# A change to a kernel

A Trainium2 kernel in raw Bass. Each change is traced through the code before it is run; then its result is given, and at the end why.

## The inputs

From the reference program:

~~~python
D_MODEL = 1024
BATCH = 1
SEQ = 512
DEPTH = 2
DEC_BATCH = 8
DEC_SEQ = 16
PAST_LEN = 256
CHUNK = 64
Q_BLOCK = 128
N_EVEN = (DEPTH + 1) // 2
N_ODD = DEPTH // 2
ALPHA = (2 * DEPTH) ** 0.25
BETA = (8 * DEPTH) ** -0.25
EPS = 1e-5
NEG_INF = -1e30
MLA_HEADS = 8
Q_LORA = 256
KV_LORA = 128
MLA_NOPE_DIM = 64
MLA_ROPE_DIM = 32
MLA_QK_DIM = MLA_NOPE_DIM + MLA_ROPE_DIM
MLA_V_DIM = 64
MLA_ROPE_THETA = 10000.0
MLA_W = MLA_HEADS * MLA_V_DIM
DIFF_HEADS = 4
DIFF_HD = 64
DIFF_ROT = DIFF_HD // 4
ROPE_THETA = 500000.0
DIFF_W = DIFF_HEADS * 2 * DIFF_HD
SB_HEADS = 16
SB_HD = 64
SB_W = SB_HEADS * SB_HD
EVEN_SECTIONS = (Q_LORA, KV_LORA, MLA_ROPE_DIM, MLA_W, DIFF_W, DIFF_W, DIFF_W, DIFF_W)
EVEN_IN = Q_LORA + KV_LORA + MLA_ROPE_DIM + MLA_W + 4 * DIFF_W
EVEN_OUT = MLA_W + DIFF_W
DV_START = Q_LORA + KV_LORA + MLA_ROPE_DIM + MLA_W + 2 * DIFF_W
kernel_name = 'hybrid_stream_mla_diff_stickbreak_step'
~~~

The reference program's inputs, by name, type and shape:

~~~text
x_prompt: float32 [1, 512, 1024]
x_sample: float32 [8, 16, 1024]
cache_mla_ckv: float32 [1, 8, 256, 128]
cache_mla_krope: float32 [1, 8, 256, 32]
cache_diff_k: float32 [1, 8, 256, 4, 2, 64]
cache_diff_v: float32 [1, 8, 256, 4, 128]
cache_sb_k: float32 [1, 8, 256, 16, 64]
cache_sb_v: float32 [1, 8, 256, 16, 64]
w_in_even: float32 [1, 1024, 2976]
q_norm_g: float32 [1, 256]
w_uq: float32 [1, 256, 768]
kv_norm_g: float32 [1, 128]
w_uk: float32 [1, 128, 8, 64]
w_uv: float32 [1, 128, 8, 64]
diff_lambda_q: float32 [1, 2, 64]
diff_lambda_k: float32 [1, 2, 64]
diff_subln_g: float32 [1, 128]
w_out_even: float32 [1, 1024, 1024]
ln_even_g: float32 [1, 1024]
ln_even_b: float32 [1, 1024]
w_in_odd: float32 [1, 1024, 4096]
w_out_odd: float32 [1, 1024, 1024]
ln_odd_g: float32 [1, 1024]
ln_odd_b: float32 [1, 1024]
~~~

## The kernel

This version passes the check below. Parts that the changes do not touch are left out, as marked.

~~~python
from contextlib import ExitStack
import math
import numpy as np
import concourse.bass as bass
from concourse import mybir
F32 = mybir.dt.float32
BF16 = mybir.dt.bfloat16
ALU = mybir.AluOpType
ACT = mybir.ActivationFunctionType
AX_X = mybir.AxisListType.X
P = 128
D = 1024
KD = D // P
SEQ, STREAMS, NEW, PAST = 512, 8, 16, 256
PT_TILES = SEQ // P
TILES = PT_TILES + 1
S_TILE = PT_TILES
TOK = TILES * P
CKV_SLOTS = 2
STAGES = 3
F32R = mybir.dt.float32r
MASKS = 2 * P + NEW
SMALL = 13
ALPHA = 4 ** 0.25
EPS = 1e-5
MH, NOPE, ROT, MV = 8, 64, 32, 64
QK = NOPE + ROT
QL, KVL = 256, 128
SEC_A = QL + KVL + ROT
DH, HD, DROT = 4, 64, 16
MLA_W = MH * MV
DIFF_W = DH * 2 * HD
LAM_INIT = 0.8 - 0.6 * math.exp(-0.3 * 0)
MLA_SCALE = QK ** -0.5
HEAD_SCALE = HD ** -0.5
GROUPS, GH = 4, 4
GW = GH * HD
DIFF_ROWS = DH * 2 * NEW
QUAD = 2 * NEW
def softmax_pipeline(steps, fills, behind, after):
    jobs, later = [], {}
    samples = [j for j, s in enumerate(steps) if s[0] in ("MS", "DS")]
    def weighted(s):
        return [("turn", s)] + ([("turn2", s)] if s[0] == "M" else [])
    for i, now in enumerate(steps):
        jobs.append(("score", now))
        if i >= 3:
            s = steps[i - 3]
            jobs.append(("value", s))
            for turns_on, job in after(s):
                later.setdefault(i + turns_on, []).append(job)
        if i >= 2:
            jobs += weighted(steps[i - 2])
        jobs.append(("exp", now))
        jobs += later.pop(i, [])
        for bundle in fills.get(i, []):
            jobs += bundle
        for j in samples:
            if i == max([j - 2, 0] + [k for k in samples if k < j]):
                jobs += [("cacheT",) + steps[j] + (k,) for k in range(2)] if steps[j][0] == "DS" else [("cacheT",) + steps[j]]
        jobs.append(("weigh", now))
        for bundle in behind.get(i, []):
            jobs += bundle
    return jobs
COST = {"k": 2.9, "v": 2.9, "q": 3.5, "g": 3.5, "out": 2.8, "kT": 0.25, "xT": 0.5}
def cost(bundle):
    return sum(COST.get(job[0], 0.0) for job in bundle)
def share(bundles, room):
    total, out, i, spent = sum(map(cost, bundles)), [], 0, 0.0
    for k in range(len(room)):
        want, turn = total * sum(room[:k + 1]) / sum(room), []
        while i < len(bundles) and (k == len(room) - 1 or spent + cost(bundles[i]) / 2 <= want):
            spent += cost(bundles[i])
            turn.append(bundles[i])
            i += 1
        out.append(turn)
    return out
ROOM = {"3": 0.8, "0": 1.3, "S": 1.0, "2": 0.8, "1": 1.1}
def stick_pipeline(steps, fills, after):
    jobs, later = [], {}
    samples = [j for j, s in enumerate(steps) if s[0] == "BS"]
    for i, now in enumerate(steps):
        fill = fills[i]
        jobs.append(("score", now))
        for bundle in fill[:1]:
# ... lines 86 to 91 left out
        for bundle in fill[1:]:
# ... lines 93 to 106 left out
def mingle(prompt, samples):
    n = len(prompt) // len(samples)
    return [s for i, one in enumerate(samples) for s in prompt[i * n:(i + 1) * n] + [one]]
HALF = 256
QUARTERS = 4
SECTIONS = [name + i for name in ("A", "dv", "dk", "dq", "G", "gd") for i in "01"]
# ... lines 113 to 115 left out
SECTIONS += ["out100", "out110", "out101", "out111"]
def convert(*sections):
    return [("cvt", QUARTERS * SECTIONS.index(s) + k) for s in sections for k in range(QUARTERS)]
def beside(bundles, conversions):
    n = len(bundles)
    return [b + conversions[len(conversions) * i // n:len(conversions) * (i + 1) // n] for i, b in enumerate(bundles)]
def flat_jobs(bundles):
    return [job for bundle in bundles for job in bundle]
def out_blocks(job):
    _, layer, part, t, h = job
    return (range(0, 6 if layer else 4), range(6 if layer else 4, 8), range(0, 8))[part]
def last_part(schedule, layer, t, h):
    return 2 if ("out", layer, 2, t, h) in schedule else 1
def make_schedule():
    tiles = range(TILES)
    first, second = convert("A0"), convert("A1")
    def layer0(t):
        return [("xT", 0, t, 0), ("xT", 0, t, 1)]
    jobs = layer0(0) + first + [("A", 0, 0)] + layer0(1)
# ... lines 135 to 155 left out
    for kind, half, order, coming in (("dk", 0, tiles, "dk1"), ("dk", 1, tiles, "dq0"), ("dq", 0, queries, "dq1"), ("dq", 1, queries, "G0"),
                                      ("G", 0, tiles, "G1"), ("G", 1, tiles, "gd0"), ("gd", 0, gates, "gd1"), ("gd", 1, gates, "out000")):
# ... lines 158 to 162 left out
    fills = {i: [] for i in range(len(steps))}
    for i, bundle in zip(turns, work):
        fills[i].append(bundle)
        if bundle[0][0] in ("dk", "dq"):
            fills[i + 1].append([(bundle[0][0] + "T",) + bundle[0][1:]])
        if bundle[0][0] == "gd" and bundle[0][2] == 1:
            fills[i].append([("mcvt", bundle[0][1])])
    fills[0].insert(0, [("qa", 0), ("qa", 1)])
    fills[24].append([("clear",)])
    fills[25].append([("qblocks",)])
    second = convert("out010")
    fills[39].append([("gate", 3)])
    fills[40].append([("gate", 2)])
    fills[43] += [[("ogT", 3, 1)]]
    fills[44] += [[("ogT", 2, 1)]]
    fills[46] += [[("gate", 1)]]
    behind = {43: [[("out", 0, 0, 0, 0)], second[:1]], 44: [[("out", 0, 0, 1, 0)], second[1:2]],
              45: [[("out", 0, 0, S_TILE, 0)], second[2:]], 46: [[("out", 0, 2, 3, 0)]]}
    def after(s):
        if s[0] == "DS":
            return [(1, ("dsT", s[1]))]
        if s[0] == "D":
            return [(1, ("post", s[1])), (2, ("norm", s[1]))] if s[2] == DH - 1 else []
        return [(1, ("om",))] if s == ("MS", STREAMS - 1) else []
    jobs += softmax_pipeline(steps, fills, behind, after)
    last_sample, light, last = steps[-3:]
    jobs[-1:] = [("turn", light), ("weigh", last), ("value", last_sample), ("ogT", 1, 1), ("value", light), ("dsT", STREAMS - 1)]
    jobs += [("turn", last), ("od",), ("value", last)]
    jobs += [("post", S_TILE), ("norm", S_TILE), ("gate", S_TILE), ("post", 0), ("out", 0, 2, 2, 0), ("ogT", S_TILE, 1)]
    right = convert("out001")
    jobs += [("norm", 0), ("gate", 0), ("out", 0, 1, 1, 0), ("ogT", 0, 1)] + right[:3]
    jobs += [("out", 0, 1, S_TILE, 0), ("stats", 0, 2, 0), ("stats", 0, 1, 0), ("out", 0, 1, 0, 0)] + right[3:]
    right = convert("out011")
    jobs += right[:2] + [("stats", 0, S_TILE, 0), ("stats", 0, 0, 0)] + right[2:]
    def finish(t):
        return [("out", 0, 2, t, 1), ("ln", 0, t), ("shift", 0, t)]
    def layer1(t):
        return [("xT", 1, t, 0), ("xT", 1, t, 1)]
    coming = convert("k0")
    jobs += finish(0) + finish(1) + layer1(0) + finish(2) + layer1(1) + finish(3) + coming[:1] + layer1(2) + coming[1:] + finish(S_TILE)
    def project(g):
        if g:
            keys = [[("k", g, 0)]] + [[("k", g, t), ("kT", g, t - 1)] for t in tiles[1:]]
        else:
            keys = [[("k", g, 0)] + layer1(3), [("k", g, 1), ("kT", g, 0)],
                    [("k", g, 2), ("kT", g, 1)], [("k", g, 3), ("kT", g, 2)]]
        fill = beside(keys, convert(f"v{g}"))
        after_keys, after_values = ("g", "q") if g + 1 < GROUPS else ("q", "g")
        values = [[("v", g, t)] for t in tiles]
        if g:
            values[0] += [("kT", g, S_TILE)]
            fill += beside(values, convert(f"{after_keys}{g}"))
        else:
            fill += [values[0], [("kT", g, 3)] + layer1(S_TILE) + values[1], [("k", g, S_TILE)]]
# ... lines 217 to 222 left out
        for bundle, job in zip(gates[1:], (("sig", g, 0), ("silu", g, 0), ("sig", g, 1))):
# ... lines 224 to 227 left out
    steps, fills = [], []
# ... lines 229 to 245 left out
    before, first, last = steps[-3:]
# ... lines 247 to 249 left out
    jobs += [("value", first)] + operand[1:2] + [("out", 1, 1, 1, 0), ("value", last), ("otile", 0)] + operand[2:]
# ... lines 251 to 254 left out
SLOTS = {"pair0": (0, 1), "pair1": (2, 3), "turn0": (4,), "turn1": (5,), "value0": (6,), "proj0": (7,),
         "score0": (0,), "score1": (1,), "turn2": (2,), "proj1": (3,)}
SHARED = ("turn0", "turn1", "value0", "proj0")
PLAIN = {"other": SHARED + ("score0", "score1", "turn2", "proj1")}
PAIRED = {"score": ("pair0", "pair1"), "other": SHARED}
RING_OF = {"score": "score"}
# ... lines 261 to 279 left out
    for i, job in enumerate(schedule):
# ... lines 281 to 295 left out
def turn_blocks(step):
    if step[0] in ("M", "D"):
        return [(j * P, P) for j in range(step[1] + 1)]
    if step[0] == "B":
        return [(j * P, P) for j in range(step[2] + 1)]
    return [(0, P), (P, P), (PAST, NEW)]
def width(step):
    a, n = turn_blocks(step)[-1]
    return a + n
def trunk_kernel(nc, a, out):
# ... lines 306 to 312 left out
    def sem(name):
        return ctx.enter_context(nc.semaphore(name))
    def alloc(stack, name, shape, dt=F32):
        return stack.enter_context(nc.sbuf_tensor(name, [P] + shape, dt))
    with ctx:
        def sb(name, shape, dt=F32):
            return alloc(ctx, name, shape, dt)
# ... lines 320 to 335 left out
        coef = sb("coef", [8, 3])
# ... lines 337 to 358 left out
        g_sub = alloc(l0, "g_sub", [2 * HD])
# ... lines 360 to 368 left out
        ss = alloc(l0, "ss", [3, 10])
# ... lines 370 to 373 left out
        sq2 = flat(uq)[:, 1024:1536]
# ... lines 375 to 386 left out
        od_n = {3: flat(x_sb)[:, 8 * 512:9 * 512], 2: flat(x_sb)[:, 6 * 512:7 * 512], 1: flat(x_sb)[:, 5 * 512:6 * 512],
                0: lat_flat[:, 512:1024], S_TILE: lat_flat[:, 0:512]}
        gate_of = {3: flat(uq)[:, 0:512], 2: flat(uq)[:, 512:1024], 1: lat_flat[:, 1024:1536], 0: lat_flat[:, 1536:2048],
                   S_TILE: ckv_c[:, :, :, :].rearrange("p a b c -> p (a b c)")}
# ... lines 391 to 412 left out
        def q_blocks(g):
            return qblk1[:, g % 2, :].rearrange("p (b k c) -> p b k c", b=STREAMS, k=2)
        gains1 = [kT[:, 0, :, :].rearrange("p a b -> p (a b)")[:, 0:D], v_n[:, 0, :, :].rearrange("p a b -> p (a b)")[:, 0:D]]
        l1.close()
        pair = [ctx.enter_context(nc.psum_tensor(f"pair{i}", [P, 2, 512], F32)) for i in range(2)]
        bank = {b: ctx.enter_context(nc.psum_tensor(b, [P, 512], F32)) for b in ("turn0", "turn1", "value0", "proj0")}
        bank |= {"pair0": pair[0], "pair1": pair[1], "score0": pair[0][:, 0, :], "score1": pair[0][:, 1, :],
                 "turn2": pair[1][:, 0, :], "proj1": pair[1][:, 1, :]}
        filled = {b: sem(f"filled_{b}") for b in bank}
        drained = {b: sem(f"drained_{b}") for b in bank}
        consts_in, small_in = sem("consts_in"), sem("small_in")
        xres_in = [sem(f"xres_in{t}") for t in range(TILES)]
        x_in = [sem(f"x_in{t}") for t in range(TILES)]
        gains_in, gains1_in = sem("gains_in"), sem("gains1_in")
        stage_in = [sem(f"stage_in{i}") for i in range(STAGES)]
        hi_done, cvt_done = sem("hi_done"), sem("cvt_done")
        xhi_done = sem("xhi_done")
        upper_read = sem("upper_read")
        ocvt_hi, ocvt_done = sem("ocvt_hi"), sem("ocvt_done")
        ckv_in = [sem(f"ckv_in{i}") for i in range(CKV_SLOTS)]
        kr_in, newv_in = sem("kr_in"), sem("newv_in")
        newckv_in = [sem(f"newckv_in{i}") for i in range(2)]
        dk_in = [sem(f"dk_in{i}") for i in range(2)]
        dv_in = [sem(f"dv_in{i}") for i in range(2)]
        kc_in = [sem(f"kc_in{i}") for i in range(2)]
        vc_in = [sem(f"vc_in{i}") for i in range(2)]
        rms_done, uq_done, rot_done = sem("rms_done"), sem("uq_done"), sem("rot_done")
        setup_done = sem("setup_done")
        blocks_done = sem("blocks_done")
        max_done, weigh_done = sem("max_done"), sem("weigh_done")
        soft_done, stick_done = sem("soft_done"), sem("stick_done")
        dve_lam, act_lam = sem("dve_lam"), sem("act_lam")
        kr_done, tanh_done, silu_done = sem("kr_done"), sem("tanh_done"), sem("silu_done")
        gate_e, gate_m, gate_s, gates_done = sem("gate_e"), sem("gate_m"), sem("gate_s"), sem("gates_done")
        pow_in, pow_out = sem("pow_in"), sem("pow_out")
        post_done, ln_done = sem("post_done"), sem("ln_done")
        stats_done, gained = sem("stats_done"), sem("gained")
# ... lines 450 to 457 left out
        def ps(job):
            return bank[where[job][0]]
        def score_view(job):
            s = job[1]
            return ps(job)[:, :, 0:width(s)] if s[0] == "B" else ps(job)[:, 0, 0:width(s)]
        def maps(s):
            return 2 if s[0] in ("M", "D", "B") else 1
        def prob(s, i):
            return probs0[:, nth[s] % 2, i, 0:width(s)]
        def turned(s, i):
            return wT1[:, nth[s] % 2, i, :] if s in stick_no else wT0[nth[s] % 2][i]
        def stick_view(s):
            p = probs1[:, nth[s] % 3, :, 0:width(s)]
            return p if s[0] == "B" else p[:, 0, :]
        def wait_filled(eng, job):
            eng.wait_ge(filled[where[job][0]], where[job][1])
        def wait_drained(eng, job):
            eng.wait_ge(drained[where[job][0]], where[job][1])
        def wait_bank(eng, job):
            for b, n in where[job][2]:
                eng.wait_ge(drained[b], n)
        def sums_of(t):
            return slice(DH, 2 * DH) if t == S_TILE else slice(0, DH)
        def tok(t):
            return slice(t * P, (t + 1) * P)
        def new(b):
            return slice(SEQ + b * NEW, SEQ + (b + 1) * NEW)
        def ordinal(kinds, pick=lambda j: True):
            js = [j for j in schedule if j[0] in kinds and pick(j)]
            return {j: i + 1 for i, j in enumerate(js)}
        pow_no = ordinal(("rms", "post", "ln"))
        rot_no = ordinal(("dq", "dk"))
        last_query = [j for j in schedule if j[0] == "dqT"][-1]
        ln_no = ordinal(("ln",))
        stats_later = {j[1:] for j in schedule if j[0] == "stats"}
        ends = {("out", layer, last_part(schedule, layer, t, h), t, h) for layer in range(2) for t in range(TILES) for h in range(2)}
        stats_jobs = [j[1:] if j[0] == "stats" else (j[1],) + j[3:] for j in schedule
                      if j[0] == "stats" or (j in ends and (j[1],) + j[3:] not in stats_later)]
        stats_no = {j: i + 1 for i, j in enumerate(stats_jobs)}
        gate_no = ordinal(("sig",))
        two_parts_no = ordinal(("xT", "ogT"))
        ocvt_no = ordinal(("mcvt", "ocvt", "otile"))
        silu_jobs = [j for j in schedule if j[0] in ("G", "gd")]
        silu_no = {j: i + 1 for i, j in enumerate(silu_jobs)}
        product_no = ordinal(("G",))
        post_no = ordinal(("gate",))
        kn_no = ordinal(("k",))
        blocks_no = ordinal(("qblocks", "gblocks"))
        oval_no = ordinal(("value",), lambda j: j[1][0] in ("DS", "BS"))
        oval_jobs = list(oval_no)
        oval_turns = {j[1]: ("dsT", j[1][1]) if j[1][0] == "DS" else ("bsT",) + j[1][1:] for j in oval_jobs}
        exp_no = ordinal(("score",), lambda j: j[1][0] in ("M", "MS", "D", "DS"))
        weigh_no = {s: i + 1 for i, s in enumerate(exp_steps)}
        units = {}
        for j in schedule:
            for sec in sections_of(j):
                units.setdefault(sec, [j, j])[1] = j
        stick_no = {s: i + 1 for i, s in enumerate(sb_steps)}
        by_act = [s for s in sb_steps if s[1] == GROUPS - 1]
        last_value = {j[1][1]: j for j in schedule if j[0] == "value" and j[1][0] == "B"}
        w0 = a["w_in_even"].rearrange("a k c -> (a k) c")
        w1 = a["w_in_odd"].rearrange("a k c -> (a k) c")
# ... lines 520 to 544 left out
        def _(sp):
            C_Q, C_G = SEC_A + MLA_W, SEC_A
            column0 = {"A": 0, "G": C_G, "dq": C_Q, "dk": C_Q + DIFF_W, "dv": C_Q + 2 * DIFF_W, "gd": C_Q + 3 * DIFF_W}
            def load_quarter(n):
                sec, k = SECTIONS[n // QUARTERS], n % QUARTERS
                dst, arrived = stage[:, n % STAGES, :], stage_in[n % STAGES]
                if sec[:3] == "out":
                    layer, part, half = int(sec[3]), int(sec[4]), int(sec[5])
                    row = (4 * part + k) * P
                    sp.dma_start(dst, wo[layer][row:row + P, half * 512:(half + 1) * 512]).then_inc(arrived, 16)
                    return
                if sec[:-1] in column0:
# ... lines 557 to 572 left out
            def load_diff_k(b):
                sp.dma_start(dk_c[:, b % 2, :, :], dk_cache[:, b, :, :]).then_inc(dk_in[b % 2], 16)
            def load_diff_v(b):
                sp.dma_start(dv_c[:, b % 2, :, :], dv_cache[:, b, :, :]).then_inc(dv_in[b % 2], 16)
            def load_diff_new(b):
                sp.dma_start(newv[0:NEW, :], dv_s[b * NEW:(b + 1) * NEW, :]).then_inc(newv_in, 16)
            def load_latent_new(b):
                sp.dma_start(newckv[0:NEW, b % 2, :], ckv_s[b * NEW:(b + 1) * NEW, :]).then_inc(newckv_in[b % 2], 16)
            def load_stick_k(g, b):
                sp.dma_start(k_c[:, b % 2, :, :], sk_cache[:, b, :, g * GW:(g + 1) * GW]).then_inc(kc_in[b % 2], 16)
            def load_stick_v(g, b):
                sp.dma_start(v_c[:, b % 2, :, :], sv_cache[:, b, :, g * GW:(g + 1) * GW]).then_inc(vc_in[b % 2], 16)
                if b == 0:
                    sp.wait_ge(stored_v[g], 16)
                sp.dma_start(newv1[0:NEW, b % 2, :],
                             sv_s[b * NEW:(b + 1) * NEW, g * GW:(g + 1) * GW]).then_inc(vc_in[b % 2], 16)
# ... lines 589 to 591 left out
            def reload_x(tiles_):
                for t in tiles_:
                    src = x_p[:, t, :] if t < PT_TILES else x_s
                    sp.dma_start(x_sb[:, t, :], src).then_inc(xres_in[t], 16)
            for job in schedule:
# ... lines 597 to 603 left out
                if kind == "latT" and job[1] == S_TILE:
                    sp.wait_ge(stored_ckv, 16 * 2)
                    for b in range(2):
                        load_latent_new(b)
                if kind == "value" and job[1][0] == "MS":
                    b = job[1][1] + 2
                    if b < STREAMS:
                        wait_filled(sp, job)
                        sp.dma_start(ckv_c[:, b % 2, :, :], ckv_cache[:, b, :, :]).then_inc(ckv_in[b % 2], 16)
                        load_latent_new(b)
                if job == last_m:
                    wait_filled(sp, job)
                    for b in range(2):
                        load_diff_k(b)
                        load_diff_v(b)
                    sp.wait_ge(stored_dv, 16)
                    load_diff_new(0)
                if job == ("ogT", 0, 1):
                    wait_filled(sp, job)
                    for i, name in enumerate(("ln_even_g", "ln_even_b")):
                        sp.dma_start(gains[i], a[name].rearrange("a c -> (a c)").partition_broadcast(P)).then_inc(gains_in, 16)
                if kind == "cacheT" and job[1] == "DS" and job[3] == 1 and job[2] + 2 < STREAMS:
                    wait_filled(sp, job)
                    load_diff_k(job[2] + 2)
                if kind == "value" and job[1][0] == "DS":
                    wait_filled(sp, job)
                    if job[1][1] + 2 < STREAMS:
                        load_diff_v(job[1][1] + 2)
                    if job[1][1] + 1 < STREAMS:
                        load_diff_new(job[1][1] + 1)
                if job == ("score", ("D", 3, 3)):
                    wait_filled(sp, job)
                    sp.wait_ge(blocks_done, blocks_no[("qblocks",)])
                    reload_x([0])
                if job == ("score", ("D", 1, 3)):
                    wait_filled(sp, job)
                    reload_x([1])
                if kind == "ogT" and job[1] in (1, 2, 3):
                    wait_filled(sp, job)
                    if job[1] == 1:
# ... lines 644 to 672 left out
                if job == ("ocvt", 5):
                    wait_filled(sp, last_value[GROUPS - 2])
                    wait_filled(sp, last_samples_before)
                    sp.wait_ge(stored_vn[0], 16 * PT_TILES * GROUPS // 2)
                    sp.wait_ge(stored_v[GROUPS - 2], 16)
                    for i, name in enumerate(("ln_odd_g", "ln_odd_b")):
# ... lines 679 to 681 left out
        def _(pool):
            nc.gpsimd.memset(minus_half[:, :], -0.5).then_inc(pool_step, 1)
            pool.wait_ge(pool_step, 1)
            pool.wait_ge(x_in[PT_TILES - 1], 16)
            pool.dma_start(probs[:, 0, 0:MASKS], a["c_masks"]).then_inc(small_in, 16)
            for buf, name in ((sel, "c_sel"), (sign, "c_sign")):
# ... lines 688 to 699 left out
            for job in schedule:
                kind = job[0]
                if kind == "rms":
                    pool.wait_ge(pow_in, pow_no[job])
                    nc.gpsimd.tensor_tensor(ss[:, 2, :], ss[:, 1, :], minus_half[:, :], ALU.pow).then_inc(pow_out, 1)
                    pool.wait_ge(rms_done, 1)
                    pool.dma_start(ckv_s, lat[:, S_TILE, QL:QL + KVL]).then_inc(stored_ckv, 16)
                    pool.dma_start(kr_s, lat[:, S_TILE, QL + KVL:]).then_inc(stored_ckv, 16)
                    pool.wait_ge(stored_ckv, 32)
                    pool.dma_start(ckv_p, lat[:, 0:PT_TILES, QL:QL + KVL]).then_inc(stored_ckv, 16)
                    pool.dma_start(kr_p, lat[:, 0:PT_TILES, QL + KVL:]).then_inc(stored_ckv, 16)
                elif kind == "dk":
                    _, t, half = job
# ... lines 713 to 725 left out
                elif kind == "post":
                    pool.wait_ge(pow_in, pow_no[job])
                    sums = sums_of(job[1])
                    nc.gpsimd.tensor_tensor(ss[:, 2, sums], ss[:, 1, sums], minus_half[:, 0:DH], ALU.pow).then_inc(pow_out, 1)
                elif kind == "ln":
                    i = ln_no[job] % 2
                    pool.wait_ge(pow_in, pow_no[job])
                    if ln_no[job] > 2:
                        n = ln_no[job] - 2
# ... lines 735 to 752 left out
            for i in range(2):
                pool.wait_ge(stored_kn[i], 16 * TILES * GROUPS // 2)
                pool.wait_ge(stored_vn[i], 16 * PT_TILES * GROUPS // 2)
            for i in range(4):
                pool.wait_ge(stored_rot[i], 16 * len(range(i, 2 * TILES, 4)))
        @block.tensor
        def _(pe):
            def mm(o, l, r, first, last):
                return nc.tensor.matmul(o, l, r, start=first, stop=last)
            def product(o, sta, mov, first, last):
                (s_hi, s_lo), (m_hi, m_lo) = sta, mov
                mm(o, s_hi, m_hi, first, False)
                mm(o, s_hi, m_lo, False, False)
                return mm(o, s_lo, m_hi, False, last)
            def x_block(k, cols):
                return xT_hi[:, k, cols], xT_lo[:, k, cols]
            def w_block(sec, c0, n):
                slot = SECTIONS.index(sec) % 2
                return w_hi[:, slot, c0:c0 + n], w_lo[:, slot, c0:c0 + n]
            def wait_quarter(job, sec, quarter):
                if units[sec][0] == job:
                    pe.wait_ge(cvt_done, QUARTERS * SECTIONS.index(sec) + quarter + 1)
            def project(job, t):
                wait_bank(pe, job)
                for i, sec in enumerate(sections_of(job)):
                    n = SEC_A - HALF if sec == "A1" else HALF
                    for k in range(KD):
                        wait_quarter(job, sec, k // 2)
                        m = product(ps(job)[:, i * HALF:i * HALF + n], x_block(k, tok(t)), w_block(sec, k * HALF, n),
                                    k == 0, k == KD - 1)
                m.then_inc(filled[where[job][0]], 1)
            def transposes(job, pieces):
                wait_bank(pe, job)
                for c0, src in pieces:
                    r, c = src.shape
                    i = nc.tensor.transpose(ps(job)[0:c, c0:c0 + r], src, ident[0:r, 0:r])
                i.then_inc(filled[where[job][0]], 1)
            pe.wait_ge(consts_in, 16)
            for job in schedule:
# ... lines 792 to 868 left out
                elif kind == "score":
# ... lines 870 to 873 left out
                    if s[0] == "M":
                        _, t, pair = s
                        pe.wait_ge(kr_done, PT_TILES)
                        for j in range(4):
                            wait_drained(pe, ("latT", j))
# ... lines 879 to 973 left out
                elif kind == "value":
                    s = job[1]
                    wait_bank(pe, job)
                    wait_drained(pe, ("turn", s))
                    o, w = ps(job), turned(s, 0)
                    blocks = turn_blocks(s)
# ... lines 980 to 1035 left out
                elif kind in ("dsT", "bsT"):
                    value = ("value", (kind[:2].upper(),) + job[1:])
                    n = oval_no[value]
                    wait_drained(pe, value)
                    transposes(job, [(0, oval[:, (n - 1) % 2, :])])
                elif kind == "om":
                    wait_drained(pe, ("value", ("MS", STREAMS - 1)))
                    wait_bank(pe, job)
                    for pair in range(MH // 2):
# ... lines 1045 to 1048 left out
                elif kind == "od":
                    wait_drained(pe, ("dsT", STREAMS - 1))
                    transposes(job, [(h * P, od_T[:, h, :]) for h in range(DH)])
                elif kind == "ogT":
                    t = job[1]
                    pe.wait_ge(post_done, post_no[("gate", t)])
                    transposes(job, [(i * P, od_n[t][:, i * P:(i + 1) * P]) for i in range(4)])
                elif kind == "out":
                    _, layer, part, t, h = job
                    if layer == 0 and part:
                        wait_drained(pe, ("ogT", t, 1))
                    ks = out_blocks(job)
                    begun = 4 if part == 2 and h and ("begin", layer, t) in where else 0
# ... lines 1062 to 1099 left out
        def transposed(job):
            h, t = (job[3], job[2]) if job[0] == "xT" else (job[2], job[1])
            ks = slice(4 * h, 4 * h + 4)
            return (lambda buf: buf[:, ks, tok(t)]), ps(job)[:, :].rearrange("p (k n) -> p k n", k=4)
        def words_of(n):
            if SECTIONS[n // QUARTERS] != "A1":
                return lambda buf: buf
            return lambda buf: buf.rearrange("p (k c) -> p k c", k=2)[:, :, 0:SEC_A - HALF]
        def heads_of(job):
            if job[0] == "mcvt":
                return o_mT, slice(0, MH // 2), tok(job[1])
            if job[0] == "otile":
                return oT, slice(2 * GROUPS - 2, 2 * GROUPS), tok(job[1])
            return oT, slice(job[1], job[1] + 1), slice(0, TOK)
        def wait_heads(eng, job):
            if job[0] == "mcvt":
                wait_filled(eng, ("gd", job[1], 1))
                eng.wait_ge(silu_done, max(product_no.values()))
                return
# ... lines 1119 to 1122 left out
            elif job[1] < S_TILE:
                wait_drained(eng, ("value", ("B", g, job[1], 1)))
            if job[0] == "ocvt" or job[1] == S_TILE:
                wait_drained(eng, ("bsT", g, STREAMS // 2 - 1))
        @block.scalar
        def _(act):
            steps_done = [0]
            def link(ins):
                steps_done[0] += 1
                ins.then_inc(act_step, 1)
                act.wait_ge(act_step, steps_done[0])
            for job in schedule:
# ... lines 1135 to 1140 left out
                elif kind == "cvt":
# ... lines 1142 to 1145 left out
                    elif k == 0 and sec >= 2:
                        wait_filled(act, units[SECTIONS[sec - 2]][1])
                    act.wait_ge(stage_in[n % STAGES], 16 * (n // STAGES + 1))
                    piece = words_of(n)
# ... lines 1150 to 1158 left out
                elif kind in ("G", "gd"):
# ... lines 1160 to 1167 left out
                    m = TOK // 2 if kind == "G" else HALF
                    nc.scalar.activation(gtmp0[n % 2][:, 0:m], ps(job)[:, 0:m], ACT.Tanh, scale=0.5).then_inc(tanh_done, 1)
                elif kind == "latT" and job[1] < PT_TILES:
                    wait_filled(act, job)
                    nc.scalar.copy(mlaK[NOPE:QK, :, tok(job[1])],
                                   ps(job)[NOPE:QK, 3 * P:].unsqueeze(1).broadcast_to([ROT, MH, P])).then_inc(kr_done, 1)
                elif kind == "uq":
                    _, t, h = job
# ... lines 1176 to 1178 left out
                elif kind == "qT":
# ... lines 1180 to 1182 left out
                    if t < PT_TILES:
                        nc.scalar.mul(qT[0:QK, 4 * h:4 * h + 4, tok(t)], src[0:QK], MLA_SCALE).then_inc(done, 1)
                    else:
                        nc.scalar.mul(qT[0:NOPE, 4 * h:4 * h + 4, tok(t)], src[0:NOPE], MLA_SCALE)
# ... lines 1187 to 1218 left out
                elif kind == "exp":
# ... lines 1220 to 1222 left out
                    if weigh_no[s] > 2:
                        last = exp_steps[weigh_no[s] - 3]
                        wait_filled(act, ("turn2" if last[0] == "M" else "turn", last))
                    r = nth[s] % 8
                    for i in range(maps(s)):
# ... lines 1228 to 1230 left out
                elif kind == "score" and job not in exp_no:
                    s = job[1]
                    e, z = stick_view(s), score_view(job)
                    if stick_no[s] > 3:
                        last = sb_steps[stick_no[s] - 4]
                        wait_filled(act, ("turn2" if last[0] == "B" else "turn", last))
                    wait_filled(act, job)
                    link(nc.scalar.activation(e, z, ACT.Abs))
# ... lines 1239 to 1253 left out
                elif kind == "om":
                    wait_filled(act, job)
                    nc.scalar.copy(o_mT[:, :, tok(S_TILE)], ps(job)[:, :].rearrange("p (k n) -> p k n", k=4)).then_inc(done, 1)
                elif kind == "turn" and (job[1][0] == "B" or job[1] in by_act):
                    s = job[1]
                    w = wT1[:, nth[s] % 2, 0, :]
                    wait_filled(act, job)
                    if s[0] == "B":
                        nc.scalar.copy(w[:, 0:width(s)], ps(job)[:, 0:width(s)]).then_inc(done, 1)
                    else:
                        nc.scalar.copy(w[:, 0:2 * P], ps(job)[:, 0:2 * P])
                        nc.scalar.copy(w[0:NEW, 2 * P:3 * P], ps(job)[0:NEW, 2 * P:3 * P]).then_inc(done, 1)
                elif kind == "turn2" and job[1] in by_act:
                    s = job[1]
                    wait_filled(act, job)
                    nc.scalar.copy(wT1[:, nth[s] % 2, 1, 0:width(s)], ps(job)[:, 0:width(s)]).then_inc(done, 1)
                elif kind == "value" and job[1][0] == "D":
                    _, t, h = job[1]
                    r = nth[job[1]] % 8
                    wait_filled(act, job)
                    nc.scalar.mul(od_n[t][:, h * P:(h + 1) * P], ps(job)[:, 0:P], coef[:, r, 0:1]).then_inc(done, 1)
                elif kind == "value" and job[1][0] == "MS":
                    b = job[1][1]
                    wait_filled(act, job)
                    nc.scalar.copy(o_mlaT[:, :, b * NEW:(b + 1) * NEW],
                                   ps(job)[:, 0:P].rearrange("p (h q) -> p h q", h=MH)).then_inc(done, 1)
                elif job in oval_no:
                    n = oval_no[job]
                    if n > 2:
                        wait_filled(act, oval_turns[oval_jobs[n - 3][1]])
                    wait_filled(act, job)
                    nc.scalar.copy(oval[:, (n - 1) % 2, :], ps(job)[:, 0:P]).then_inc(done, 1)
                elif kind == "dsT":
                    b = job[1]
                    wait_filled(act, job)
                    nc.scalar.copy(od_T[:, :, b * NEW:(b + 1) * NEW],
                                   ps(job)[:, 0:P].rearrange("p (h q) -> p h q", h=DH)[:, :, 0:NEW]).then_inc(done, 1)
                elif kind == "od":
                    wait_filled(act, job)
                    nc.scalar.copy(od_n[S_TILE], ps(job)[:, :]).then_inc(done, 1)
                elif job == ("ln", 0, 0):
                    nc.scalar.preload_act_table_set("natural_log_exp_and_others")
# ... lines 1296 to 1305 left out
                elif kind == "v":
                    _, g, t = job
                    wait_filled(act, job)
                    if g >= 2 and t == 0:
                        act.wait_ge(stored_vn[g % 2], 16 * PT_TILES * (g // 2))
                        act.wait_ge(stored_v[g - 2], 16)
                    nc.scalar.copy(v_n[:, g % 2, t, :], ps(job)[:, 0:GW]).then_inc(done, 1)
# ... lines 1313 to 1317 left out
                elif kind == "g":
                    _, g, blk, part = job
                    wait_filled(act, job)
                    if g >= 2:
                        wait_drained(act, last_value[g - 2])
                        wait_drained(act, ("bsT", g - 2, STREAMS // 2 - 1))
                    nc.scalar.copy(gT[:, g % 2, blk, part * TOK // 2:(part + 1) * TOK // 2], ps(job)[:, 0:TOK // 2]).then_inc(done, 1)
                elif kind == "sig":
# ... lines 1326 to 1338 left out
        def _(dve):
            v = nc.vector
            steps_done = [0]
            def link(ins):
                steps_done[0] += 1
                ins.then_inc(dve_step, 1)
                dve.wait_ge(dve_step, steps_done[0])
            def rotate(x, table, tmp):
                cos, sin = (table[:, :, i].broadcast_to(list(x.shape)) for i in range(2))
                link(v.tensor_tensor(tmp, x[:, :, ::-1, :], sin, ALU.mult))
                link(v.tensor_tensor(x, x, cos, ALU.mult))
                return v.tensor_tensor(x, x, tmp, ALU.add)
            v.memset(kr_c[:, 0:2 * ROT], 0.0).then_inc(setup_done, 1)
            for job in schedule:
# ... lines 1353 to 1370 left out
                elif kind == "rms":
# ... lines 1372 to 1382 left out
                    v.tensor_scalar(ss[:, 1, 0:TILES], ss[:, 0, 0:TILES], 1.0 / QL, EPS, ALU.mult, ALU.add)
                    v.tensor_scalar(ss[:, 1, TILES:], ss[:, 0, TILES:], 1.0 / KVL, EPS, ALU.mult, ALU.add).then_inc(pow_in, 1)
                    dve.wait_ge(pow_out, pow_no[job])
                    v.tensor_tensor(q_, q_, ss[:, 2, 0:TILES].unsqueeze(2).broadcast_to([P, TILES, QL]), ALU.mult)
                    link(v.tensor_tensor(c_, c_, ss[:, 2, TILES:].unsqueeze(2).broadcast_to([P, TILES, KVL]), ALU.mult))
# ... lines 1388 to 1392 left out
                elif kind == "lam":
# ... lines 1394 to 1399 left out
                    link(v.tensor_tensor(lam4[:, 0:2, :], lam4[:, 0:2, :], lam4[:, 2:4, :], ALU.mult))
                    v.tensor_reduce(lam[:, 0:2], lam4[:, 0:2, :], AX_X, ALU.add).then_inc(dve_lam, 1)
                    dve.wait_ge(act_lam, 1)
                    link(v.tensor_tensor(lam[:, 4:5], lam[:, 3:4], lam[:, 2:3], ALU.subtract))
# ... lines 1404 to 1457 left out
                elif job in exp_no:
                    s = job[1]
                    m, r = maps(s), nth[s] % 8
                    wait_filled(dve, job)
                    v.tensor_reduce(peak[:, r, 0:m], ps(job)[:, 0:m, 0:width(s)], AX_X, ALU.max, negate=True).then_inc(max_done, 1)
                elif kind == "stick":
                    s = job[1]
# ... lines 1465 to 1473 left out
                elif kind == "weigh" and job[1] in weigh_no:
# ... lines 1475 to 1482 left out
                    elif s[0] == "D":
                        link(v.scalar_tensor_tensor(out=coef[:, r, 2:3], in0=total[:, r, 0:1], scalar=lam[:, 5:6],
                                                    in1=coef[:, r, 1:2], op0=ALU.mult, op1=ALU.mult))
                        v.scalar_tensor_tensor(out=prob(s, 0), in0=prob(s, 1), scalar=coef[:, r, 2:3], in1=prob(s, 0),
                                               op0=ALU.mult, op1=ALU.add).then_inc(weigh_done, 1)
                    else:
                        v.tensor_scalar(csel[:, s[1] % 2, :], sel[:, :], coef[:, r, 0:1], sign[:, 0:1],
# ... lines 1490 to 1521 left out
                elif kind == "G":
# ... lines 1523 to 1525 left out
                    dve.wait_ge(tanh_done, n)
                    v.scalar_tensor_tensor(out=g_, in0=g_, scalar=1.0, in1=ps(job)[:, 0:TOK // 2], op0=ALU.add,
                                           op1=ALU.mult).then_inc(done, 1)
                    for t in range(PT_TILES):
                        wait_drained(dve, ("value", ("M", t, blk)))
                    if part == 1:
                        wait_drained(dve, ("om",))
                    wait_drained(dve, job)
                    v.scalar_tensor_tensor(out=o, in0=o, scalar=0.5, in1=g_, op0=ALU.mult, op1=ALU.mult).then_inc(silu_done, 1)
                elif kind == "gd":
                    _, t, half = job
                    n = silu_no[job]
                    wait_filled(dve, last_query)
                    if t == S_TILE:
                        wait_filled(dve, ("om",))
                    dve.wait_ge(tanh_done, n)
                    v.scalar_tensor_tensor(out=gate_of[t][:, half * HALF:(half + 1) * HALF], in0=gtmp0[n % 2][:, 0:HALF], scalar=1.0,
                                           in1=ps(job)[:, 0:HALF], op0=ALU.add, op1=ALU.mult).then_inc(done, 1)
                elif kind == "clear":
                    link(v.memset(qblk[:, :, :, :], 0.0))
                elif kind == "qblocks":
                    for half in range(2):
                        wait_drained(dve, ("dqT", S_TILE, half))
                    for i in range(2):
                        r = slice(HD * i, HD * (i + 1))
                        ins = v.tensor_copy(qblk[r, :, :, i * NEW:(i + 1) * NEW],
                                            dqT[S_TILE][r].rearrange("p h (b q) -> p b h q", b=STREAMS))
                    ins.then_inc(blocks_done, 1)
                elif kind == "post":
                    t = job[1]
                    o = od_n[t]
                    if t < PT_TILES:
                        for h in range(DH):
                            wait_drained(dve, ("value", ("D", t, h)))
                    else:
                        wait_drained(dve, ("od",))
                    o3 = o.rearrange("p (h c) -> p h c", h=DH)
                    s3 = sq2.rearrange("p (h c) -> p h c", h=DH)
                    link(v.tensor_tensor(sq2, o, o, ALU.mult))
                    link(v.tensor_reduce(ss[:, 0, sums_of(t)], s3, AX_X, ALU.add))
                    v.tensor_scalar(ss[:, 1, sums_of(t)], ss[:, 0, sums_of(t)], 1.0 / (2 * HD), EPS, ALU.mult, ALU.add).then_inc(pow_in, 1)
                    link(v.tensor_tensor(o3, o3, g_sub[:, :].unsqueeze(1).broadcast_to([P, DH, 2 * HD]), ALU.mult))
                elif kind == "norm":
                    t = job[1]
                    o3 = od_n[t].rearrange("p (h c) -> p h c", h=DH)
                    dve.wait_ge(pow_out, pow_no[("post", t)])
                    link(v.tensor_tensor(o3, o3, ss[:, 2, sums_of(t)].unsqueeze(2).broadcast_to([P, DH, 2 * HD]), ALU.mult))
                elif kind == "gate":
                    t = job[1]
                    for half in range(2):
                        wait_drained(dve, ("gd", t, half))
                    v.scalar_tensor_tensor(out=od_n[t], in0=od_n[t], scalar=0.5, in1=gate_of[t], op0=ALU.mult,
                                           op1=ALU.mult).then_inc(post_done, 1)
                elif kind == "out":
                    _, layer, part, t, h = job
                    x_ = x_sb[:, t, h * 512:(h + 1) * 512]
                    if part != 1:
                        if layer == 0:
                            dve.wait_ge(xres_in[t], 16)
                        wait_filled(dve, job)
                        v.scalar_tensor_tensor(out=x_, in0=x_, scalar=ALPHA, in1=ps(job)[:, :], op0=ALU.mult,
                                               op1=ALU.add).then_inc(done, 1)
                    else:
                        wait_drained(dve, ("out", layer, 0, t, h))
                        wait_filled(dve, job)
                        v.tensor_tensor(x_, x_, ps(job)[:, :], ALU.add).then_inc(done, 1)
                    if job in ends and (layer, t, h) not in stats_later:
                        wait_drained(dve, job)
                        v.bn_stats(bn[:, t, 6 * h:6 * h + 6], x_).then_inc(stats_done, 1)
                elif kind == "stats":
                    _, layer, t, h = job
                    wait_drained(dve, ("out", layer, last_part(schedule, layer, t, h), t, h))
                    v.bn_stats(bn[:, t, 6 * h:6 * h + 6], x_sb[:, t, h * 512:(h + 1) * 512]).then_inc(stats_done, 1)
                elif kind == "ln":
# ... lines 1600 to 1604 left out
                    link(v.bn_aggr(mv[:, i, :], bn[:, t, :].rearrange("p (a b) -> p a b", a=2)))
                    v.tensor_scalar(mv[:, i, 1:2], mv[:, i, 1:2], EPS, None, ALU.add).then_inc(pow_in, 1)
                    dve.wait_ge(gains_in if layer == 0 else gains1_in, 32)
                    v.scalar_tensor_tensor(out=x_, in0=x_, scalar=mv[:, i, 0:1], in1=(gains if layer == 0 else gains1)[0],
                                           op0=ALU.subtract, op1=ALU.mult).then_inc(gained, 1)
                elif kind == "shift":
                    _, layer, t = job
                    n = ln_no[("ln", layer, t)]
                    dve.wait_ge(gained, n)
                    dve.wait_ge(pow_out, pow_no[("ln", layer, t)])
                    halves = 2 if n == len(ln_no) else 1
                    for h in range(halves):
                        cols = slice(h * 512, D if halves == 1 else (h + 1) * 512)
                        x_ = x_sb[:, t, cols]
                        v.scalar_tensor_tensor(out=x_, in0=x_, scalar=rstd[:, n % 2, :],
                                               in1=(gains if layer == 0 else gains1)[1][:, cols],
                                               op0=ALU.mult, op1=ALU.add).then_inc(ln_done, 1)
                elif kind == "kT":
                    _, g, t = job
# ... lines 1624 to 1646 left out
_INS = ['x_prompt', 'x_sample', 'cache_mla_ckv', 'cache_mla_krope', 'cache_diff_k', 'cache_diff_v', 'cache_sb_k',
# ... lines 1648 to 1650 left out
_OUTS = [(1, SEQ, D), (STREAMS, NEW, D), (1, 1, SEQ, KVL), (1, 1, SEQ, ROT), (1, 1, SEQ, DH, 2, HD),
# ... lines 1652 to 1665 left out
    def rope(rot, theta):
        half = rot // 2
        inv = np.exp(np.float32(-math.log(theta)) * np.arange(half, dtype=np.float32) * np.float32(2.0 / rot))
        ang = pos[:, None] * inv[None, :].astype(np.float32)
        both = np.stack([np.cos(ang), np.cos(ang), -np.sin(ang), np.sin(ang)], 1).astype(np.float32)
        return np.ascontiguousarray(both.reshape(TILES, P, 2, 2, half).transpose(1, 0, 2, 3, 4))
    return {"c_ident": np.eye(P, dtype=np.float32), "c_masks": masks, "c_sel": sel, "c_sign": sign,
            "c_ropem": rope(ROT, 10000.0), "c_roped": rope(DROT, 500000.0)}
def kernel(**inputs):
# ... lines 1675 to 1678 left out
    for name, x in list((n, inputs[n]) for n in _INS) + list(shape_constants().items()):
        x = np.ascontiguousarray(x)
        arrays[f"in_{name}_dram"] = x
        aps[name] = nc.dram_tensor(f"in_{name}_dram", x.shape, mybir.dt.from_np(x.dtype), kind="ExternalInput").ap()
    outs = [nc.dram_tensor(f"out_{i}_dram", shape, F32, kind="ExternalOutput").ap() for i, shape in enumerate(_OUTS)]
# ... lines 1684 to 1687 left out
~~~

## The check

Each version is built for the chip and then run in the instruction-level simulator with its race detector on. The run must end, and the outputs must be finite and agree with the reference within bounds. A version can fail by a data race, a semaphore race, a deadlock, NaN or inf, wrong values, a read of memory that it has not written, or a refusal by the build. The simulator fills memory that was never written with NaN and refuses most reads of bytes that still belong to an earlier tile.

## Change 1, to the kernel above

~~~diff
--- before.py
+++ after.py
@@ -44,6 +44,9 @@
         return [("turn", s)] + ([("turn2", s)] if s[0] == "M" else [])
     for i, now in enumerate(steps):
         jobs.append(("score", now))
+        between = fills.get(i, [])
+        if now[0] == "MS":
+            jobs += flat_jobs(between)
         if i >= 3:
             s = steps[i - 3]
             jobs.append(("value", s))
@@ -53,8 +56,8 @@
             jobs += weighted(steps[i - 2])
         jobs.append(("exp", now))
         jobs += later.pop(i, [])
-        for bundle in fills.get(i, []):
-            jobs += bundle
+        if now[0] != "MS":
+            jobs += flat_jobs(between)
         for j in samples:
             if i == max([j - 2, 0] + [k for k in samples if k < j]):
                 jobs += [("cacheT",) + steps[j] + (k,) for k in range(2)] if steps[j][0] == "DS" else [("cacheT",) + steps[j]]
@@ -186,14 +189,13 @@
         return [(1, ("om",))] if s == ("MS", STREAMS - 1) else []
     jobs += softmax_pipeline(steps, fills, behind, after)
     last_sample, light, last = steps[-3:]
-    jobs[-1:] = [("turn", light), ("weigh", last), ("value", last_sample), ("ogT", 1, 1), ("value", light), ("dsT", STREAMS - 1)]
-    jobs += [("turn", last), ("od",), ("value", last)]
-    jobs += [("post", S_TILE), ("norm", S_TILE), ("gate", S_TILE), ("post", 0), ("out", 0, 2, 2, 0), ("ogT", S_TILE, 1)]
-    right = convert("out001")
-    jobs += [("norm", 0), ("gate", 0), ("out", 0, 1, 1, 0), ("ogT", 0, 1)] + right[:3]
-    jobs += [("out", 0, 1, S_TILE, 0), ("stats", 0, 2, 0), ("stats", 0, 1, 0), ("out", 0, 1, 0, 0)] + right[3:]
-    right = convert("out011")
-    jobs += right[:2] + [("stats", 0, S_TILE, 0), ("stats", 0, 0, 0)] + right[2:]
+    jobs[-1:] = [("turn", light), ("weigh", last), ("value", last_sample), ("turn", last), ("dsT", STREAMS - 1), ("value", light)]
+    jobs += [("od",), ("value", last), ("ogT", 1, 1), ("post", S_TILE), ("post", 0), ("norm", S_TILE), ("gate", S_TILE)]
+    jobs += [("norm", 0), ("gate", 0), ("out", 0, 2, 2, 0), ("ogT", S_TILE, 1)]
+    right, upper = convert("out001"), convert("out011")
+    jobs += right[:2] + [("out", 0, 1, 1, 0), ("ogT", 0, 1)] + right[2:3] + [("out", 0, 1, S_TILE, 0)]
+    jobs += [("stats", 0, 2, 0), ("stats", 0, 1, 0)] + right[3:] + [("out", 0, 1, 0, 0)] + upper[:2]
+    jobs += [("stats", 0, S_TILE, 0), ("stats", 0, 0, 0)] + upper[2:]
     def finish(t):
         return [("out", 0, 2, t, 1), ("ln", 0, t), ("shift", 0, t)]
     def layer1(t):
@@ -428,6 +430,7 @@
         hi_done, cvt_done = sem("hi_done"), sem("cvt_done")
         xhi_done = sem("xhi_done")
         upper_read = sem("upper_read")
+        subln_done = sem("subln_done")
         ocvt_hi, ocvt_done = sem("ocvt_hi"), sem("ocvt_done")
         ckv_in = [sem(f"ckv_in{i}") for i in range(CKV_SLOTS)]
         kr_in, newv_in = sem("kr_in"), sem("newv_in")
@@ -486,6 +489,7 @@
             js = [j for j in schedule if j[0] in kinds and pick(j)]
             return {j: i + 1 for i, j in enumerate(js)}
         pow_no = ordinal(("rms", "post", "ln"))
+        first_post = min(pow_no[j] for j in pow_no if j[0] == "post")
         rot_no = ordinal(("dq", "dk"))
         last_query = [j for j in schedule if j[0] == "dqT"][-1]
         ln_no = ordinal(("ln",))
@@ -501,6 +505,7 @@
         silu_no = {j: i + 1 for i, j in enumerate(silu_jobs)}
         product_no = ordinal(("G",))
         post_no = ordinal(("gate",))
+        subln_no = ordinal(("gd",), lambda j: j[2] == 1)
         kn_no = ordinal(("k",))
         blocks_no = ordinal(("qblocks", "gblocks"))
         oval_no = ordinal(("value",), lambda j: j[1][0] in ("DS", "BS"))
@@ -618,8 +623,8 @@
                         load_diff_v(b)
                     sp.wait_ge(stored_dv, 16)
                     load_diff_new(0)
-                if job == ("ogT", 0, 1):
-                    wait_filled(sp, job)
+                if job == ("cvt", QUARTERS * SECTIONS.index("out011")):
+                    wait_filled(sp, ("ogT", 0, 1))
                     for i, name in enumerate(("ln_even_g", "ln_even_b")):
                         sp.dma_start(gains[i], a[name].rearrange("a c -> (a c)").partition_broadcast(P)).then_inc(gains_in, 16)
                 if kind == "cacheT" and job[1] == "DS" and job[3] == 1 and job[2] + 2 < STREAMS:
@@ -1271,7 +1276,11 @@
                     _, t, h = job[1]
                     r = nth[job[1]] % 8
                     wait_filled(act, job)
-                    nc.scalar.mul(od_n[t][:, h * P:(h + 1) * P], ps(job)[:, 0:P], coef[:, r, 0:1]).then_inc(done, 1)
+                    if h == 0 and pow_no[("post", t)] > first_post:
+                        act.wait_ge(pow_in, pow_no[("post", t)] - 1)
+                    o, c = od_n[t][:, h * P:(h + 1) * P], sums_of(t).start + h
+                    link(nc.scalar.activation(o, ps(job)[:, 0:P], ACT.Square, scale=coef[:, r, 0:1], accum_out=ss[:, 0, c:c + 1]))
+                    nc.scalar.mul(o, ps(job)[:, 0:P], coef[:, r, 0:1]).then_inc(done, 1)
                 elif kind == "value" and job[1][0] == "MS":
                     b = job[1][1]
                     wait_filled(act, job)
@@ -1541,6 +1550,11 @@
                     dve.wait_ge(tanh_done, n)
                     v.scalar_tensor_tensor(out=gate_of[t][:, half * HALF:(half + 1) * HALF], in0=gtmp0[n % 2][:, 0:HALF], scalar=1.0,
                                            in1=ps(job)[:, 0:HALF], op0=ALU.add, op1=ALU.mult).then_inc(done, 1)
+                    if half == 1:
+                        for h in range(2):
+                            wait_drained(dve, ("gd", t, h))
+                        g3 = gate_of[t].rearrange("p (h c) -> p h c", h=DH)
+                        v.tensor_tensor(g3, g3, g_sub[:, :].unsqueeze(1).broadcast_to([P, DH, 2 * HD]), ALU.mult).then_inc(subln_done, 1)
                 elif kind == "clear":
                     link(v.memset(qblk[:, :, :, :], 0.0))
                 elif kind == "qblocks":
@@ -1559,12 +1573,9 @@
                             wait_drained(dve, ("value", ("D", t, h)))
                     else:
                         wait_drained(dve, ("od",))
-                    o3 = o.rearrange("p (h c) -> p h c", h=DH)
-                    s3 = sq2.rearrange("p (h c) -> p h c", h=DH)
-                    link(v.tensor_tensor(sq2, o, o, ALU.mult))
-                    link(v.tensor_reduce(ss[:, 0, sums_of(t)], s3, AX_X, ALU.add))
+                        link(v.tensor_tensor(sq2, o, o, ALU.mult))
+                        link(v.tensor_reduce(ss[:, 0, sums_of(t)], sq2.rearrange("p (h c) -> p h c", h=DH), AX_X, ALU.add))
                     v.tensor_scalar(ss[:, 1, sums_of(t)], ss[:, 0, sums_of(t)], 1.0 / (2 * HD), EPS, ALU.mult, ALU.add).then_inc(pow_in, 1)
-                    link(v.tensor_tensor(o3, o3, g_sub[:, :].unsqueeze(1).broadcast_to([P, DH, 2 * HD]), ALU.mult))
                 elif kind == "norm":
                     t = job[1]
                     o3 = od_n[t].rearrange("p (h c) -> p h c", h=DH)
@@ -1572,8 +1583,7 @@
                     link(v.tensor_tensor(o3, o3, ss[:, 2, sums_of(t)].unsqueeze(2).broadcast_to([P, DH, 2 * HD]), ALU.mult))
                 elif kind == "gate":
                     t = job[1]
-                    for half in range(2):
-                        wait_drained(dve, ("gd", t, half))
+                    dve.wait_ge(subln_done, subln_no[("gd", t, 1)])
                     v.scalar_tensor_tensor(out=od_n[t], in0=od_n[t], scalar=0.5, in1=gate_of[t], op0=ALU.mult,
                                            op1=ALU.mult).then_inc(post_done, 1)
                 elif kind == "out":
~~~

### Trace

1. The diff in order.
   - `softmax_pipeline`: at "MS" steps the fill bundles move from after `("exp", now)` to between `("score", now)` and `("value", s)`.
   - `make_schedule` tail: `turn last`, `dsT`, `od`, `ogT 1 1`, both `post` jobs, `norm`, `gate`, the out blocks and the conversions are reordered. `upper` names the out011 conversions.
   - New semaphore `subln_done`, with `first_post` and `subln_no`.
   - SP: the layer 0 `gains` loads move from job `("ogT", 0, 1)` to the first out011 conversion.
   - ACT, `value` of a "D" step: a wait on `pow_in`, then a Square into `od_n[t]` with `accum_out=ss[:, 0, c:c+1]`, linked, then the old `mul`.
   - DVE, `gd` half 1: `gate_of[t]` is multiplied in place by `g_sub`, incrementing `subln_done`.
   - DVE `post`: squares and reduce only for S_TILE; the `g_sub` multiply is gone.
   - DVE `gate`: waits on `subln_done` instead of the two drained counts.

2. MS fills. Indices 2, 5, ..., 23 are taken to be the MS steps (`mingle` gives two prompt steps per sample). At i = 5 the order becomes score 5, fills, value 2, turn 3, exp 5. Could a fill wait on a job now behind it? `G` waits on `("value", ("M", t, blk))`, but the only value it overtakes at step i is step i-3, itself an MS value. `G` part 1 waits on `om`, queued after the value of MS 7 at step 26, beyond any MS step. `wait_bank` counts come from assign_banks, which is left out and reads the schedule. No printed wait turns backwards here.

3. Tail on PE. The last pipeline job, `("weigh", last)`, is replaced, and the order becomes turn light, weigh last, value last_sample, turn last, dsT 7, value light, od, value last, ogT 1 1, post S, post 0.
   - `turn last` now precedes `value light`. With `wT0[nth[s] % 2]`, consecutive indices take different slots if nth runs over the steps. The previous tenant of last's slot, last_sample, is read by PE before `turn last`; the Trainium skill's tensor page has matmuls completing in program order, so the filled count of `turn last` covers that read. How nth is built is unseen.
   - `dsT` waits for value last_sample drained, issued earlier. `od` waits on `dsT`, earlier too.
   - `ogT 1 1` precedes `out 0 2 2 0`, whose `xres_in[2]` depends on the reload made at `ogT 1`. That order holds.

4. Gains load. SP reaches the first out011 conversion after `("ogT", 0, 1)` in the new list, and still executes `wait_filled(sp, ("ogT", 0, 1))`. It is no earlier than before, and `ln` still waits `gains_in` at 32.

5. Square on ACT. The source is PSUM, `scale` is a per-partition SBUF operand, and output and accumulator are SBUF fp32: legal for ScalarE. (coef·x)² summed over 128 columns is the sum of squares that DVE formed before. The `link` orders Square before `mul` over the same `od_n` bytes. Column c is 0 to 3 for prompt tiles, since `sums_of(t).start` is 0. DVE reads `ss[:, 0, 0:4]` in `post` after `wait_drained(dve, ("value", ("D", t, h)))`; that increment sits on the `mul` behind the link, so it covers the accumulator write.

6. Folded gain. The fold waits for both `gd` halves drained, so the in-place multiply sees finished values. `subln_no` counts half-1 `gd` jobs in schedule order and DVE alone increments in that order, so `gate` waits for its own tile or a later one. Who writes `g_sub`, and where DVE first waits for it, lies in left-out lines; `gd` runs far into the D steps, whereas `lam` must have run before the first D weigh. The factors 0.5, gate, gain and rstd all still multiply.

7. Removed lines in `post`. The `link` on the gain multiply goes; `norm` then reads `od_n[t]`, which was last written by ACT and covered by the drained waits at the head of `post`. For S_TILE the two indented links remain under the else branch, where `wait_drained(dve, ("od",))` precedes them. Closed.

8. The new `pow_in` wait. Prompt tiles share columns 0 to 3, so ACT must not overwrite them before the preceding `post` has read them. The lines are
   `if h == 0 and pow_no[("post", t)] > first_post:` and
   `act.wait_ge(pow_in, pow_no[("post", t)] - 1)`.
   `pow_no` is the ordinal over "rms", "post", "ln" in schedule order. With one rms job: rms 1. Posts issued by `after` are tiles 3, 2, 1 (gates at 39, 40 and 46 agree), giving 2, 3, 4. The tail then lists `("post", S_TILE), ("post", 0)`, giving 5 and 6.
   - Tile 3: 2 > 2 is false, no wait.
   - Tile 2: waits for 2, the post of tile 3.
   - Tile 1: waits for 3, the post of tile 2. If the D steps go tile by tile, value (D,3,3) falls at step 31 with its post at 32, the step in which value (D,2,0) also falls; tile 1 is similar, post and value both at 38.
   - Tile 0: 6 > 2, so ACT waits for `pow_in >= 5`.

9. Who makes `pow_in` reach 5? Each rms, post and ln increments it once on DVE, and Pool uses exactly those ordinals. After post 1 the value is 4. The fifth increment is the `tensor_scalar` of `("post", S_TILE)`, which uses columns 4 to 7 and does not even conflict. Could DVE run that before ACT reaches value (D,0,0)? In `post` S_TILE DVE executes `wait_drained(dve, ("od",))`. That drain is ACT's own `nc.scalar.copy(od_n[S_TILE], ...)` at job `od`.

10. Order on ACT. Values of steps up to index 44 are emitted in the pipeline, before the tail; `value light` is also before `od`; only `value last` follows it. Could (D,0,0) be `last`? `after` emits a post when the value of head 3 passes through the pipeline, while post 0 is written only by hand in the tail, which fits `last` being (D,0,3) and `light` being (D,0,2). Then (D,0,0) is near index 42, its value near step 45, well before `od`. The step list itself is in the left-out part of make_schedule.

11. The cycle: ACT blocks at value (D,0,0) on `pow_in >= 5`. DVE can supply 5 only at post S_TILE, after `od` is drained by ACT, which sits behind the blocked wait on the same in-order queue. PE cannot drain for it either, since `od` needs `("dsT", 7)` drained, also by ACT. Later `ln` increments lie behind post S on DVE. No other printed line increments `pow_in`.

12. Weighing. The columns, fold, gains and tail orders close on printed lines or leave unseen builders. The wait in step 8 subtracts one from an ordinal that now counts the sample tile's post ahead of tile 0's, so it demands an event behind itself. This holds on every schedule consistent with the printed tail. The forecast is a deadlock around the first head of tile 0; the remaining doubt is the unseen step order.

Verdict before the run: it deadlocks (chance of passing: 4 in 100).

### Result

The version deadlocked.

~~~text
DeadlockException: Deadlock detected!
simulate(): machine quiescent with 14 timeline(s) still parked — deadlock:
  Core 0: DVE waits for ACT, ACT waits for DVE.
  Core 0: DVE is stuck at I-11748 (Reciprocal, kernel.py:1487): drained_pair1 (Sem115) is 22 and must be >= 23. ACT I-9546 (Activation, kernel.py:1233) would add 1, but comes 3 instructions after I-9541, where ACT is stuck; 25 more instructions would add to it.
  Core 0: ACT is stuck at I-9541 (Activation, kernel.py:1282): pow_in (Sem176) is 4 and must be >= 5. DVE I-11797 (TensorScalarPtr,
~~~

## Trying a fix

Steps 8, 9 and 11 found it. The message has ACT stuck on `pow_in`, 4 against 5, and DVE stuck earlier on `drained_pair1`, 22 against 23, which ACT supplies later. Tile 0 must wait for the preceding prompt post, number 4, rather than the sample tile's post.

~~~diff
--- before.py
+++ after.py
@@ -1278,5 +1278,5 @@
                     wait_filled(act, job)
                     if h == 0 and pow_no[("post", t)] > first_post:
-                        act.wait_ge(pow_in, pow_no[("post", t)] - 1)
+                        act.wait_ge(pow_in, max(n for j, n in pow_no.items() if j[0] == "post" and j[1] < PT_TILES and n < pow_no[("post", t)]))
                     o, c = od_n[t][:, h * P:(h + 1) * P], sums_of(t).start + h
                     link(nc.scalar.activation(o, ps(job)[:, 0:P], ACT.Square, scale=coef[:, r, 0:1], accum_out=ss[:, 0, c:c + 1]))
~~~

For tile 0 the maximum picks tile 1's post, 4, which `pow_in` had reached when the run stopped; tiles 2 and 1 keep 2 and 3. That post is the last reader of columns 0 to 3, and its increment follows the read, so the columns stay protected. Later `pow_in` increments follow on DVE. The reordered tail, the first wait for `g_sub` and the moved gains load were never reached or rest on unseen lines, and may hide another fault. Chance of passing: 85 in 100.

The patched version passed the check.

The pass confirms that tile 0's wait can be met and that the code the deadlock had hidden, reordered tail included, passes the check; the patched version was not run on a chip. The patch cures the fault, adds no order and gives up nothing. "The last reader of columns 0 to 3" is too wide: tile 0's own post reads them later. The kept `first_post` guard needs a prompt tile's post to come first; otherwise `max` would get an empty list.

## Why change 1 failed

The deciding rule comes from the code: a wait must not need an event that sits behind itself, and its count must cover the last job that reads the shared bytes before they are overwritten. Before the change DVE both wrote and read these columns of `ss`, in its own order with links, so no wait on ACT was needed.

A chip would hang too (not run): the Trainium skill's PSUM page makes ScalarE and VectorE queues strict FIFO, and its hang page lists unsatisfiable waits.

The trace in hindsight. Steps 8, 9 and 11 decided it, and they hold. Step 6's "or a later one" is wrong: the count that `gate` waits for is that of its own tile's fold. Step 12 has a false word: it says that the ordinal "now" counts the sample tile's post ahead of tile 0's, but the old tail already listed them in that order, so the reordering did not make the fault. Step 11's `od` edge is real code, but DVE parked earlier, so the reported cycle closes sooner, through an ACT instruction just behind the parked one.

Steps 2, 3, 8 and 10 rested in part on a guessed step order. The reported 23 fits it: scores alternating over two pairs make index 45 the 23rd on pair1, likely the step whose exp follows the value of (D,0,0). Step 3's `xres_in[2]` order and step 6's `g_sub` load rested partly on left-out lines; the patched version passed with that code unchanged.

To carry over. When a change adds a wait whose count is computed from an ordinal over a schedule, name the job that makes that count and check that it does not sit behind the wait; take the count from the job that actually shares the bytes.
